# Layer-0 merge phase: staging buffers and step schedule of the background scan that bounds the layer-1 input weights

A Trainium2 kernel in Tile, reviewed for correctness before it was run.

## The reference

~~~python
import jax, jax.numpy as jnp
from jax import lax
import numpy as np
D_MODEL = 1024
BATCH = 1
SEQ = 512
DEPTH = 2
GRID_W = 64
CTX_LEN = 256
HEAD_DIM = 64
NA_HEADS = 8
NA_WIDTH = NA_HEADS * HEAD_DIM
WIN_R = 8
WIN_C = 16
GQA_Q_HEADS = 8
GQA_KV_HEADS = 2
GQA_GROUP = GQA_Q_HEADS // GQA_KV_HEADS
GQA_WIDTH = GQA_Q_HEADS * HEAD_DIM
GQA_KV_WIDTH = GQA_KV_HEADS * HEAD_DIM
Q_BLOCK = 128
ROPE_THETA = 10000.0
ROT_AXIS = HEAD_DIM // 2
EPS = 1e-6
SPLIT_SIZES = (NA_WIDTH, NA_WIDTH, GQA_KV_WIDTH, GQA_KV_WIDTH,
               NA_WIDTH, GQA_WIDTH, NA_WIDTH, GQA_WIDTH, D_MODEL, D_MODEL)
KV_COLS = 2 * NA_WIDTH + 2 * GQA_KV_WIDTH
IN_COLS = sum(SPLIT_SIZES)
kernel_name = "hybrid_na_gqa_prefix_dit"
def _split(p, sizes):
    outs, off = [], 0
    for s in sizes:
        outs.append(p[..., off:off + s])
        off += s
    return outs
def _rmsnorm(x, g):
    xf = x.astype(jnp.float32)
    y = xf * lax.rsqrt(jnp.mean(xf * xf, axis=-1, keepdims=True) + EPS)
    return (y * g.astype(jnp.float32)).astype(x.dtype)
def _rope_axis(x, pos):
    half = ROT_AXIS // 2
    inv = 1.0 / (ROPE_THETA ** (jnp.arange(half, dtype=jnp.float32) / half))
    ang = pos.astype(jnp.float32)[:, None] * inv[None, :]
    cos = jnp.cos(ang)[None, :, None, :].astype(x.dtype)
    sin = jnp.sin(ang)[None, :, None, :].astype(x.dtype)
    x1, x2 = x[..., :half], x[..., half:]
    return jnp.concatenate([x1 * cos - x2 * sin, x2 * cos + x1 * sin], axis=-1)
def _rope_2d(x, pos_row, pos_col):
    return jnp.concatenate([_rope_axis(x[..., :ROT_AXIS], pos_row),
                            _rope_axis(x[..., ROT_AXIS:], pos_col)], axis=-1)
def _attend(q, k, v):
    s = jnp.einsum('bqkgd,btkd->bkgqt', q, k).astype(jnp.float32) * (HEAD_DIM ** -0.5)
    p = jax.nn.softmax(s, axis=-1).astype(v.dtype)
    return jnp.einsum('bkgqt,btkd->bqkgd', p, v)
def _na_latent(q, k, v, kc, vc, rpb, rows):
    B = q.shape[0]
    wr = min(WIN_R, rows)
    qg = q.reshape(B, rows, GRID_W, NA_HEADS, HEAD_DIM)
    kg = k.reshape(B, rows, GRID_W, NA_HEADS, HEAD_DIM)
    vg = v.reshape(B, rows, GRID_W, NA_HEADS, HEAD_DIM)
    cols = np.arange(GRID_W)
    cs = np.clip(cols - WIN_C // 2, 0, GRID_W - WIN_C)
    col_idx_np = (cs[:, None] + np.arange(WIN_C)[None, :]).astype(np.int32)
    col_off_np = (col_idx_np - cols[:, None] + (WIN_C - 1)).astype(np.int32)
    rws = np.arange(rows)
    rs = np.clip(rws - wr // 2, 0, rows - wr)
    row_idx_np = (rs[:, None] + np.arange(wr)[None, :]).astype(np.int32)
    row_off_np = (row_idx_np - rws[:, None] + (WIN_R - 1)).astype(np.int32)
    col_idx = jnp.asarray(col_idx_np)
    bias_all = rpb[:, row_off_np[:, :, None, None], col_off_np[None, None, :, :]]
    bias_all = jnp.transpose(bias_all, (1, 0, 3, 2, 4)).astype(jnp.float32)
    q_rows = jnp.transpose(qg, (1, 0, 2, 3, 4))
    scale = HEAD_DIM ** -0.5
    def row_block(args):
        qr, ridx, bias = args
        kb = jnp.take(kg, ridx, axis=1)
        vb = jnp.take(vg, ridx, axis=1)
        kw = jnp.take(kb, col_idx, axis=2)
        vw = jnp.take(vb, col_idx, axis=2)
        s_win = jnp.einsum('bchd,bicjhd->bhcij', qr, kw).astype(jnp.float32) * scale + bias[None]
        s_ctx = jnp.einsum('bchd,blhd->bhcl', qr, kc).astype(jnp.float32) * scale
        s = jnp.concatenate([s_win.reshape(B, NA_HEADS, GRID_W, wr * WIN_C), s_ctx], axis=-1)
        p = jax.nn.softmax(s, axis=-1).astype(v.dtype)
        p_win = p[..., :wr * WIN_C].reshape(B, NA_HEADS, GRID_W, wr, WIN_C)
        p_ctx = p[..., wr * WIN_C:]
        return (jnp.einsum('bhcij,bicjhd->bchd', p_win, vw)
                + jnp.einsum('bhcl,blhd->bchd', p_ctx, vc))
    out = lax.map(row_block, (q_rows, jnp.asarray(row_idx_np), bias_all))
    return jnp.transpose(out, (1, 0, 2, 3, 4)).reshape(B, rows * GRID_W, NA_WIDTH)
def _gqa_latent(q, k_all, v_all):
    B, S = q.shape[0], q.shape[1]
    nb = S // Q_BLOCK
    qb = q.reshape(B, nb, Q_BLOCK, GQA_KV_HEADS, GQA_GROUP, HEAD_DIM)
    qb = jnp.transpose(qb, (1, 0, 2, 3, 4, 5))
    out = lax.map(lambda qq: _attend(qq, k_all, v_all), qb)
    return jnp.transpose(out, (1, 0, 2, 3, 4, 5)).reshape(B, S, GQA_WIDTH)
def _merge(a_att, b_att, a_z, b_z, g_a, g_b, w_o_a, w_o_b, w_out):
    o_a = (a_att * jax.nn.silu(a_z)) @ w_o_a
    o_b = (b_att * jax.nn.silu(b_z)) @ w_o_b
    merged = jax.nn.sigmoid(g_a) * o_a + jax.nn.sigmoid(g_b) * o_b
    return merged @ w_out
def _layer(x, ctx, c, c_ctx, w_ada, b_ada, norm_g, w_in, q_norm_a, k_norm_a,
           q_norm_b, k_norm_b, rpb, w_o_a, w_o_b, w_out, pos_row, pos_col, update_ctx):
    B, S, _ = x.shape
    L = ctx.shape[1]
    rows = S // GRID_W
    mod_x = jax.nn.silu(c) @ w_ada + b_ada
    shift_x, scale_x, gate_x = jnp.split(mod_x[:, None, :], 3, axis=-1)
    mod_c = jax.nn.silu(c_ctx) @ w_ada + b_ada
    shift_c, scale_c, gate_c = jnp.split(mod_c, 3)
    hx = _rmsnorm(x, norm_g) * (1.0 + scale_x) + shift_x
    hc = _rmsnorm(ctx, norm_g) * (1.0 + scale_c) + shift_c
    px = hx @ w_in
    a_k, a_v, b_k, b_v, a_q, b_q, a_z, b_z, g_a, g_b = _split(px, SPLIT_SIZES)
    pc = hc @ (w_in if update_ctx else w_in[:, :KV_COLS])
    ca_k, ca_v, cb_k, cb_v = _split(pc[..., :KV_COLS], SPLIT_SIZES[:4])
    hs = lambda t, h: t.reshape(t.shape[0], t.shape[1], h, HEAD_DIM)
    qa = _rmsnorm(hs(a_q, NA_HEADS), q_norm_a)
    ka = _rmsnorm(hs(a_k, NA_HEADS), k_norm_a)
    va = hs(a_v, NA_HEADS)
    cka = _rmsnorm(hs(ca_k, NA_HEADS), k_norm_a)
    cva = hs(ca_v, NA_HEADS)
    a_att = _na_latent(qa, ka, va, cka, cva, rpb, rows)
    qb = _rope_2d(_rmsnorm(hs(b_q, GQA_Q_HEADS), q_norm_b), pos_row, pos_col)
    kb = _rope_2d(_rmsnorm(hs(b_k, GQA_KV_HEADS), k_norm_b), pos_row, pos_col)
    vb = hs(b_v, GQA_KV_HEADS)
    ckb = _rmsnorm(hs(cb_k, GQA_KV_HEADS), k_norm_b)
    cvb = hs(cb_v, GQA_KV_HEADS)
    k_all = jnp.concatenate([ckb, kb], axis=1)
    v_all = jnp.concatenate([cvb, vb], axis=1)
    b_att = _gqa_latent(qb, k_all, v_all)
    out_x = _merge(a_att, b_att, a_z, b_z, g_a, g_b, w_o_a, w_o_b, w_out)
    x_new = x + gate_x * out_x
    if update_ctx:
        _, _, _, _, c_aq, c_bq, c_az, c_bz, c_ga, c_gb = _split(pc, SPLIT_SIZES)
        cqa = _rmsnorm(hs(c_aq, NA_HEADS), q_norm_a)[:, :, :, None, :]
        c_a_att = _attend(cqa, cka, cva).reshape(B, L, NA_WIDTH)
        cqb = _rmsnorm(hs(c_bq, GQA_Q_HEADS), q_norm_b).reshape(
            B, L, GQA_KV_HEADS, GQA_GROUP, HEAD_DIM)
        c_b_att = _attend(cqb, ckb, cvb).reshape(B, L, GQA_WIDTH)
        out_c = _merge(c_a_att, c_b_att, c_az, c_bz, c_ga, c_gb, w_o_a, w_o_b, w_out)
        ctx = ctx + gate_c * out_c
    return x_new, ctx
def setup_inputs(seed: int = 0) -> dict:
    key = jax.random.key(seed)
    ks = jax.random.split(key, 16)
    f32 = jnp.float32
    nrm = lambda k, shape, s: jax.random.normal(k, shape, f32) * s
    return {
        "x": nrm(ks[0], (BATCH, SEQ, D_MODEL), 1.0),
        "c": nrm(ks[1], (BATCH, D_MODEL), 1.0),
        "ctx": nrm(ks[2], (BATCH, CTX_LEN, D_MODEL), 1.0),
        "c_ctx": nrm(ks[3], (D_MODEL,), 1.0),
        "w_ada": nrm(ks[4], (DEPTH, D_MODEL, 3 * D_MODEL), D_MODEL ** -0.5),
        "b_ada": nrm(ks[5], (DEPTH, 3 * D_MODEL), 0.02),
        "norm_g": 1.0 + nrm(ks[6], (DEPTH, D_MODEL), 0.05),
        "w_in": nrm(ks[7], (DEPTH, D_MODEL, IN_COLS), D_MODEL ** -0.5),
        "q_norm_a": 1.0 + nrm(ks[8], (DEPTH, HEAD_DIM), 0.05),
        "k_norm_a": 1.0 + nrm(ks[9], (DEPTH, HEAD_DIM), 0.05),
        "q_norm_b": 1.0 + nrm(ks[10], (DEPTH, HEAD_DIM), 0.05),
        "k_norm_b": 1.0 + nrm(ks[11], (DEPTH, HEAD_DIM), 0.05),
        "rpb": nrm(ks[12], (DEPTH, NA_HEADS, 2 * WIN_R - 1, 2 * WIN_C - 1), 0.1),
        "w_o_a": nrm(ks[13], (DEPTH, NA_WIDTH, D_MODEL), NA_WIDTH ** -0.5),
        "w_o_b": nrm(ks[14], (DEPTH, GQA_WIDTH, D_MODEL), GQA_WIDTH ** -0.5),
        "w_out": nrm(ks[15], (DEPTH, D_MODEL, D_MODEL), D_MODEL ** -0.5),
    }
def reference(x, c, ctx, c_ctx, w_ada, b_ada, norm_g, w_in, q_norm_a, k_norm_a,
              q_norm_b, k_norm_b, rpb, w_o_a, w_o_b, w_out):
    S = x.shape[1]
    t = jnp.arange(S, dtype=jnp.int32)
    pos_row = t // GRID_W
    pos_col = t % GRID_W
    for l in range(DEPTH):
        x, ctx = _layer(x, ctx, c, c_ctx, w_ada[l], b_ada[l], norm_g[l], w_in[l],
                        q_norm_a[l], k_norm_a[l], q_norm_b[l], k_norm_b[l], rpb[l],
                        w_o_a[l], w_o_b[l], w_out[l], pos_row, pos_col,
                        l < DEPTH - 1)
    return x
_drawn_inputs = setup_inputs
def setup_inputs(seed=0):
    import zlib
    import numpy as np
    out = dict(_drawn_inputs(seed))
    spreads = {}
    factors = {'b_ada': 3.645,
     'norm_g': 3.98,
     'q_norm_a': 8.0,
     'k_norm_a': 8.0,
     'q_norm_b': 8.0,
     'k_norm_b': 8.0,
     'rpb': 8.0}
    for name, (base, spread) in spreads.items():
        noise = np.random.default_rng([zlib.crc32(name.encode()), seed]).standard_normal(out[name].shape)
        drawn = base * np.exp(spread * noise) if base else spread * noise
        out[name] = __import__('jax').numpy.asarray(drawn.astype(out[name].dtype))
    for name, factor in factors.items():
        out[name] = (out[name] * factor).astype(out[name].dtype)
    return out
~~~

## The kernel before

This version deadlocked:

~~~text
DeadlockException: Deadlock detected!
Tile xt1_1241_6387 (needed by I-6391, InstDMACopy from kernel.py::1104) is waiting for a slot of tag 'extra' of pool 'mrg0' (bufs=1); all of that tag's slots are held by wb_1200_6038.
Tile rawb_1303_6682 (needed by I-6683, InstDMACopy from kernel.py::265) is waiting for a slot of tag 'rawb' of pool 'mrg0' (bufs=4); all of that tag's slots are held by rawb_1293_6626, rawb_1295_6631, rawb_1297_6636, rawb_1301_6677.
Tile t1_1308_6722 (needed by I-6723, InstTensorTensor from kernel.py::1115) is waiting for a slot of tag 't1' of pool 'mrg0' (bufs=2); all of that tag's slots are held by t1_1292_6623, t1_1300_6674.
Tile raw_1400_7178 (needed by I-7179, InstDMACopy from kernel.py::368) is waiting for a slot of tag 'wlo' of pool 'wp' (bufs=8); all of that tag's slots are held by wlo_1318_6763, wlo_1321_6769, wlo_1324_6775, wlo_1327_6781, wlo_1330_6787, wlo_1333_6793, wlo_1336_6799, wlo_1339_6805.
Tile raw_2094_10642 (needed by I-10643, InstDMACopy from kernel.py::383) is waiting for a slot of tag 'raw' of pool 'wp' (bufs=3); all of that tag's slots are held by raw_2059_10487, raw_2062_10493, raw_2091_10636.
Tile psx_1379_7060 (needed by I-7061, InstMatmult from kernel.py::402) is waiting for a slot of tag 'x' of pool 'psx_1192' (bufs=5); all of that tag's slots are held by psx_1307_6697, psx_1340_6807, psx_1347_6845, psx_1361_6941, psx_1370_7001.
[cut]
~~~

Parts that the change does not touch are left out, as marked.

~~~python
from contextlib import ExitStack
import concourse.bass as bass
import concourse.tile as tile
from concourse import mybir
from concourse._compat import with_exitstack
F32 = mybir.dt.float32
F32R = mybir.dt.float32r
BF16 = mybir.dt.bfloat16
F16 = mybir.dt.float16
AF = mybir.ActivationFunctionType
ALU = mybir.AluOpType
AX = mybir.AxisListType.X
DM = 1024
NLAT = 512
NCTX = 256
NTOK = NLAT + NCTX
HD = 64
GRID_W = 64
ROWS = 8
KT = DM // 128
EPS = 1e-6
NEG = -1.0e30
NP_NA = (8, 8)
NH_NA = 4
STAGE_T = (1, 2)
NP_GQ = (2, 4)
NH_GQ = (3, 4)
NT_NA = 2
P_LOG = 9.7
V_UP = 2.0 ** 14
NA_ACT = (1, 3)
P_UP = 2.0 ** 14
SPLIT_POOL = (1, 3)
GATES = (3, 3)
PRE_NA, PRE_GQ = 1, 2
ON_PE, ON_DVE = mybir.EngineType.PE, mybir.EngineType.DVE
ON_ACT, ON_POOL, ON_SP = mybir.EngineType.Activation, mybir.EngineType.Pool, mybir.EngineType.SP
AT = (2, 3)
PARTS = ((0, 1), (1, 2), (2, 3), (3, 5), (5, 7), (7, 8))
PART_AT = (0, 0, 1, 2, 3, 5)
TURN = (0, 2)
AKG, YB = ((0, 1, 2), (3, 4, 5)), 5
WT = (0, 1)
XB, RX = 6, 2
C_AK, C_AV, C_BKV, C_AQ, C_BQ, C_AZ, C_BZ, C_GA, C_GB = (
# ... lines 46 to 50 left out
class Parts:
    def __init__(self, pool, own):
        self.pool, self.own = pool, own
    def tile(self, shape, dtype, tag, name, bufs):
        if tag in self.own:
            return self.own[tag]
        return self.pool.tile(shape, dtype, tag=tag, name=name, bufs=bufs)
@with_exitstack
def hybrid_kernel(es: ExitStack, tc, x, ctx, cvec, w_ada, w_ada0, small, gvec, w_in, w_o_a, w_o_b, w_out,
                  bias_int, bias_edge, rope, ident_d, out):
    nc = tc.nc
    V, S, G, T = nc.vector, nc.scalar, nc.gpsimd, nc.tensor
    cp = es.enter_context(tc.tile_pool(name="cp", bufs=1))
    bigp = es.enter_context(tc.tile_pool(name="bigp", bufs=9))
    wp = es.enter_context(tc.tile_pool(name="wp", bufs=8))
    sp = es.enter_context(tc.tile_pool(name="sp", bufs=3))
    ztp = es.enter_context(tc.tile_pool(name="ztp", bufs=2))
    drp = es.enter_context(tc.tile_pool(name="drp", bufs=1, space=bass.MemoryType.DRAM))
# ... lines 69 to 72 left out
    def big(name):
        return bigp.tile([128, 3072], F32, tag="big", name=nm(name))
    pm = {}
    def ps_pool(stack, kind, bufs, cols):
        pool = tc.tile_pool(name=nm("ps" + kind), bufs=bufs, space=bass.MemoryType.PSUM, reuse_waits="tile")
# ... lines 78 to 90 left out
    def psw(n=512, kind="w"):
# ... lines 92 to 97 left out
        return pool.tile([128, cols], F32, tag=kind, name=nm("ps" + kind))[:, :n]
    x0, ctx0 = x[0], ctx[0]
    o_lat = out[0].rearrange("(r c) d -> c r d", c=GRID_W)
    xs1 = drp.tile([NLAT, DM], F32, name="xs1")
    zs = drp.tile([128, 4, NTOK], F32, name="zs")
    gd = [drp.tile([16, 128], F32, name=f"gd{i}") for i in range(2)]
    cd = drp.tile([16, 128], F32, name="cd")
    gs = [drp.tile([128, 4, NTOK], F32, name=f"gs{c}") for c in range(4)]
    def x_src(t):
        if t < 4:
            return x0[128 * t:128 * t + 128, :]
        return ctx0[(t - 4) * 128:(t - 3) * 128, :]
    es_n = ExitStack()
    open_ps(x=5)
    ident = cp.tile([128, 128], F32, name="ident")
    st_es = ExitStack()
    stp = st_es.enter_context(tc.tile_pool(name="stp", bufs=1))
    crow = stp.tile([16, 128], F32, name="crow")
    stg = stp.tile([68, 128], F32, name="stg")
    hx0 = [[big("hx") for _ in range(2)] for _ in range(2)]
    yT = [big("yT") for _ in range(2)]
    xts0, xe0 = [], []
    npool = es_n.enter_context(tc.tile_pool(name="nrm", bufs=2, reuse_waits="tile"))
    def load_x(t):
        xe = npool.tile([128, DM + 1], F32, tag="x", name=nm("x"), bufs=XB)
        G.memset(xe[:, DM:DM + 1], (DM * EPS) ** 0.5)
        xe0.append(xe)
        xts0.append(xe[:, 0:DM])
        nc.sync.dma_start(xts0[t], x_src(t))
    S.dma_start(ident, ident_d)
    S.dma_start(stg, small)
    load_x(0)
    nc.sync.dma_start(crow, cvec)
    load_x(1)
    ada_w, raw0 = {}, []
    def ada_load(k):
        w = (npool.tile([128, 2048], F32, tag="rawx", name=nm("rawx"), bufs=RX) if k % 2 == 0
             else big("rawy")[:, 0:2048])
        nc.sync.dma_start(w, w_ada0[k])
        ada_w[k] = w
    def raw_tile():
        return wp.tile([128, 512], F32, tag="raw", name=nm("raw"), bufs=3)
    def load_raw(k):
        raw0.append(raw_tile())
        nc.sync.dma_start(raw0[k], w_in[0][128 * k:128 * k + 128, C_AK:C_AK + 512])
    for k in range(3):
        ada_load(k)
        load_raw(k)
        if k < 2:
            load_x(2 * k + 2)
            load_x(2 * k + 3)
    ada_load(3)
    ehalf = cp.tile([128, 32], F32, name="ehalf")
    G.memset(ehalf[:, 0:24], -0.5)
    cth = stp.tile([16, 128], F32, name="cth")
    csl = stp.tile([16, 128], F32, name="csl")
    asum = cp.tile([128, 24, 2, 2], F32, name="asum")
    scol = stp.tile([128, 8, 32], F32, name="scol")
    gcol = cp.tile([128, 68], F32, name="gcol")
    bsc = cp.tile([128, 2, 8], F32, name="bsc")
    g32 = cp.tile([128, 2, 8], F32, name="g32")
    zero = stp.tile([128, 256], F32, name="zero")
    V.memset(zero, 0.0)
    S.activation(cth, zero[0:16, 0:128], AF.Tanh)
    V.memset(scol, 0.0)
    def wake(n, cols):
        pt = psw(512, "t")
        for i in range(n):
            T.matmul(pt[:, :cols], zero[:, 0:128], zero[:, :cols], start=True, stop=True)
    def tanh():
        S.activation(cth, crow, AF.Tanh, scale=0.5)
    def silu():
        V.scalar_tensor_tensor(csl, cth, 1.0, crow, ALU.add, ALU.mult)
        V.tensor_scalar(csl, csl, 0.5, None, ALU.mult)
    def silu_b():
        pt = psw(16, "t")
        T.transpose(pt, csl, ident[0:16, 0:16])
        V.tensor_copy(scol[:, :, 0:2], pt.rearrange("p (v k) -> p k v", v=2))
    def constants():
        pt = psw(68, "t")
        T.transpose(pt, stg, ident[0:68, 0:68])
        V.tensor_copy(gcol, pt)
        V.tensor_scalar(bsc, gcol[:, 0:32].rearrange("p (l a k) -> p l a k", l=2, a=2)[:, :, 1, :], 1.0, None, ALU.add)
        V.tensor_scalar(g32, gcol[:, 32:48].rearrange("p (l k) -> p l k", l=2), 32.0, None, ALU.mult)
    modc = cp.tile([128, 2, 2, 16], F32, name="modc")
    s_w, dq = ehalf[:, 24:28], ehalf[:, 28:31]
    def bound_steps(a, b, pool, space):
        n = b - a
        sums = pool.tile([128, n + 1], F32, tag="wsum", name=nm("wsum"), bufs=1)
        def piece(i):
            return space[:, 768 * (i % 4):768 * (i % 4) + 672]
        def load(i):
            k, c = i // 8, 672 * (i % 8)
            G.dma_start(piece(i), w_in[1][128 * k:128 * k + 128, c:c + 672])
        def step(i):
            if i == a:
                for j in range(a, min(a + 4, b)):
                    load(j)
                return
            m = i - 1
            behind(ON_ACT, lambda: S.activation(piece(m), piece(m), AF.Abs, accum_out=sums[:, m - a:m - a + 1]))
            if m + 4 < b:
                load(m + 4)
        def done():
            if a:
                V.tensor_copy(sums[:, n:n + 1], s_w[:, 2:3])
            V.tensor_reduce(s_w[:, 2:3], sums[:, 0:n + (a > 0)], AX, ALU.max)
        return [lambda i=i: step(i) for i in range(a, b + 1)] + [done]
    def bound_done():
        shrink(s_w[:, 2:3], s_w, s_w[0:1, 3:4], 1.0)
    def scale_mod(pool):
        m = modc[:, 1].rearrange("p a b -> p (a b)")
        t = pool.tile([128, 32], F32, tag="mabs", name=nm("mabs"), bufs=1)
        s_h = pool.tile([128, 4], F32, tag="s_h", name=nm("s_h"), bufs=1)
        S.activation(t, m, AF.Abs, accum_out=s_h[:, 2:3])
        shrink(s_h[:, 2:3], s_h, s_h[0:1, 3:4], 1.0)
        V.tensor_scalar(m, m, s_h[:, 0:1], None, ALU.mult)
        V.tensor_tensor(dq[:, 0:1], s_h[:, 1:2], s_w[:, 1:2], ALU.mult)
        V.tensor_tensor(dq[:, 2:3], s_h[:, 0:1], s_w[:, 0:1], ALU.mult)
        V.tensor_scalar(dq[:, 1:2], dq[:, 0:1], 0.5, None, ALU.mult)
    def mod_finish(l, sums, k0, k1):
        n = k1 - k0
        sh, sc = modc[:, l, :, k0:k1], modc[:, l, :, 8 + k0:8 + k1]
        row = lambda a: a.unsqueeze(1).to_broadcast([128, 2, n])
        V.tensor_tensor(sh, sums[:, 0].rearrange("p k v -> p v k"), row(gcol[:, 16 * l + k0:16 * l + k1]), ALU.add)
        if n == 1:
            V.scalar_tensor_tensor(sc, sums[:, 1].rearrange("p k v -> p v k"), bsc[:, l, k0:k1],
                                   row(g32[:, l, k0:k1]), ALU.add, ALU.mult)
        else:
            V.tensor_tensor(sc, sums[:, 1].rearrange("p k v -> p v k"), row(bsc[:, l, k0:k1]), ALU.add)
            V.tensor_tensor(sc, sc, row(g32[:, l, k0:k1]), ALU.mult)
    ada_row = []
    def ada_part(q):
        k0, k1 = PARTS[q]
        m = k1 - k0
        pt = psw(256 * m, "t")
        ws = [(ada_w[k].rearrange("p (i n) -> p i n", n=256 * m), i) for k in range(k0, k1) for i in range(8 // m)]
        for i, (w, c) in enumerate(ws):
            j = i % 4
            T.matmul(pt[32 * j:32 * j + 32], scol[:, i, :], w[:, c, :], start=i < 4, stop=i > 3)
        def rest():
            row = npool.tile([128, 512], F32, tag="row", name=nm("row"), bufs=1)
            S.copy(row[:, :256 * m], pt)
            ada_row.append(row)
        return rest
    def ada_turn(q):
        k0, k1 = PARTS[q]
        m = k1 - k0
        row = ada_row.pop()
        pt = psw(256 * m, "t")
        for f in range(2 * m):
            T.transpose(pt[:, 128 * f:128 * f + 128], row[:, 128 * f:128 * f + 128], ident)
        def rest():
            sums = npool.tile([128, 2, 2, 2], F32, tag="sums", name=nm("sums"))
            V.tensor_reduce(sums.rearrange("p a f v -> p (a f) v") if m == 2 else sums[:, :, 0],
                            pt.rearrange("p (f j v) -> p f v j", f=2 * m, j=4)[:, :, 0:2, :], AX, ALU.add)
            mod_finish(0, sums[:, :, 0:m], k0, k1)
        return rest
    def ada_steps(l, tiles, halves, nv, pool, queue=None):
        cb = {}
        def load(h):
            cb[h] = pool.tile([128, 2, 512], F32, tag="cb", name=nm("cb"), bufs=1)
            for v in range(nv):
                src = cd[8 * v + 4 * h:8 * v + 4 * h + 4].rearrange("k p -> (k p)").unsqueeze(0)
                nc.sync.dma_start(cb[h][:, v, :], src.to_broadcast([128, 512]))
        def load_tile(h, i):
            cb["w"] = pool.tile([128, 512], F32, tag="rawb", name=nm("rawb"), bufs=4 if queue else 2)
            (queue or nc.sync).dma_start(cb["w"], w_ada[l, h, i])
        def dot(h, i, v):
# ... lines 267 to 269 left out
            o = w if v == nv - 1 else pool.tile([128, 512], BF16, tag="junk", name=nm("junk"), bufs=1)
# ... lines 271 to 276 left out
    def ada_sum(a, b, nv):
        s = sp.tile([128, b - a, 2], F32, tag="as", name=nm("as"), bufs=1)
# ... lines 279 to 282 left out
    def ada_gate(l, nv, pool):
        g = sp.tile([128, 2, 8], F32, tag="ag", name=nm("ag"), bufs=1)
# ... lines 285 to 290 left out
        gt = pool.tile([16, 128], F32, tag="agt", name=nm("agt"), bufs=1)
        S.copy(gt[0:n], pt[0:n, 0:128])
        nc.sync.dma_start(gd[l][0:n], gt[0:n])
    def make_hx(l, t, xt, hx, pool):
        full = pool.tile([128, 8, 128], F32, tag="full", name=nm("full"), bufs=1)
        ss = sp.tile([128, 1], F32, tag="ss1", name=nm("ss1"))
# ... lines 297 to 299 left out
        y = pool.tile([128, DM], F32, tag="y", name=nm("y"), bufs=2)
        V.tensor_scalar(y, xt, ss, None, ALU.mult)
        hp["late"] += [lambda h=h: turn_hx(l, t, y, h, hx, pool) for h in range(2)]
    def turn_hx(l, t, y, h, hx, pool):
        v = 0 if t < 4 else 1
        full = pool.tile([128, 4, 128], F32, tag="half", name=nm("half"), bufs=2)
# ... lines 306 to 315 left out
    def start_ss(t):
        junk = npool.tile([128, DM + 1], F32, tag="junk", name=nm("junk"), bufs=1)
        ss = npool.tile([128, 1], F32, tag="ss0", name=nm("ss0"), bufs=XB)
# ... lines 319 to 341 left out
    def split_hi(raw):
        hi = wp.tile([128, 512], F32R, tag="whi", name=nm("whi"), bufs=8)
        S.copy(hi, raw)
        return hi
    def split_lo(raw, hi, eng):
        lo = wp.tile([128, 512], F32R, tag="wlo", name=nm("wlo"), bufs=8)
        eng.tensor_tensor(lo, raw, F(hi), ALU.subtract)
        return hi, lo
    def raw_l1():
        return wp.tile([128, 512], F32, tag="wlo", name=nm("raw"), bufs=8)
    def split_scaled(raw, pool, x, bufs, eng):
        n = raw.shape[-1]
        pair = pool.tile([128, 512], F32, tag="whi" + x, name=nm("whi"), bufs=bufs).bitcast(F16)
# ... lines 355 to 362 left out
    def load_w(src, col0, n, nk, lo_eng, k0=0, own=None, bufs=8, scaled=False):
        pool, x = (wp, "") if own is None else (own, "x")
        res = []
        for k in range(k0, k0 + nk):
# ... lines 367 to 371 left out
            hi = pool.tile([128, 512], F32R, tag="whi" + x, name=nm("whi"), bufs=bufs)
            S.copy(hi[:, :n], raw[:, :n])
            lo = pool.tile([128, 512], F32R, tag="wlo" + x, name=nm("wlo"), bufs=bufs)
# ... lines 375 to 378 left out
    def load_w2(src, col0, nk, lo_eng, scaled=False):
        res = []
        for i in range(nk // 2):
# ... lines 382 to 388 left out
            hi = wp.tile([128, 512], F32R, tag="whi", name=nm("whi"), bufs=8)
            S.copy(hi, raw)
            lo = wp.tile([128, 512], F32R, tag="wlo", name=nm("wlo"), bufs=8)
# ... lines 392 to 414 left out
    def chan_proj(w, f, a, n0, n1, evac, late=0):
        ps = psw(n1 - n0)
        nk = len(w)
        wh = lambda k, i: w[k][i][:, 128 * f:128 * f + 128]
        act = lambda k, i: a(i, k)[:, n0:n1]
# ... lines 420 to 430 left out
    def behind(engine, fn, after=None):
        n = len(nc.cur_bb.bb.instructions)
        after = latest(engine, 1) if after is None else after
        fn()
        for i in nc.cur_bb.bb.instructions[n:]:
            if i.engine == engine:
                for last in after:
                    tc.add_manual_dep(i, last, mybir.DependencyInfo(
                        mybir.DependencyClass.NoSync, mybir.DependencyReason.DATA), reason="program order")
                after = [i.name]
    def turn_late(n):
        while len(hp["late"]) > n:
            behind(ON_PE, hp["late"].pop(0))
    def run(fill, n):
        for _ in range(min(n, len(fill))):
            fill.pop(0)()
    def open_heads(stack, name, bufs):
        hp["p"] = stack.enter_context(tc.tile_pool(name=name, bufs=bufs, reuse_waits="tile"))
        hp["sq"] = [hp["p"].tile([128, 8, HD + 1], F32, name=nm("sq"), bufs=1) for _ in range(2)]
# ... lines 450 to 462 left out
    def head_rstd(ps, nh):
        ss = sp.tile([128, 8], F32, tag="ss8", name=nm("ss8"))
# ... lines 465 to 493 left out
    def evac_na(dst, perm, g, bufs=2, copy=None):
        def f(t, ps):
            y = hp["p"].tile([128, 512], F32, tag="y", name=nm("y"), bufs=bufs)
# ... lines 497 to 517 left out
    def rope_heads(npair, ps, rs, ta, tb, dst, t):
        nh, n = 2 * npair, 128 * npair
        y = hp["p"].tile([128, 512], F32, tag="ry", name=nm("ry"), bufs=2)
        mul_heads(y[:, :n], ps, rs, nh)
        r = hp["p"].tile([128, n], F32, tag=f"rr{npair}", name=nm("rr"), bufs=4 if npair == 1 else 3)
# ... lines 523 to 531 left out
    def layer(l, hx, nxt, start):
# ... lines 533 to 537 left out
        W = w_in[l]
# ... lines 539 to 543 left out
        gk = cp.tile([128, 1], F32, name=nm("gk"))
# ... lines 545 to 549 left out
        def fill_chunks(col0, dst, spill, silu, eng):
            def evac(f, n0, n1, ps):
                if spill is None:
                    d = dst().rearrange("p (f n) -> p f n", f=4)[:, f, n0:n1]
                else:
                    d = ztp.tile([128, 512], F32, tag="zt", name=nm("zt"))[:, :n1 - n0]
# ... lines 556 to 571 left out
        def in_order(chunks, tie=False):
            res = [ld for ld, _ in chunks[:2]]
            for i, (_, pieces) in enumerate(chunks):
                res += pieces
                if i + 2 < len(chunks):
                    ld = chunks[i + 2][0]
                    res.append((lambda ld=ld: tied(ld)) if tie else ld)
# ... lines 579 to 585 left out
        def hilo_tiles(name):
            return [big(name + part).rearrange("p (f n) -> p f n", f=4) for part in "hl"]
        def hilo(src, dst, fs, lo_eng=G, parts=((0, ntok),)):
            sv = src.rearrange("p (f n) -> p f n", f=4)
# ... lines 590 to 609 left out
        def prepare():
            gated["a"] = hilo_tiles("ga")
            hilo(za, gated["a"], range(4))
            for c in (0, 2):
                tg[c] = big("tg")
                load_tg(c)
        def tg_part(c, f, n0, n1):
# ... lines 617 to 620 left out
        bgp_es = ExitStack()
        kav = big("ka").rearrange("p (j n) -> p j n", j=4)
        if first:
            w, pss = start()
# ... lines 625 to 629 left out
            def evac_ak(ts):
                n = 8 * len(ts)
                ss = sp.tile([128, 32], F32, tag="ss32", name=nm("ss32"), bufs=1)
                for i, t in enumerate(ts):
                    y = hp["p"].tile([128, 512], F32, tag="y", name=nm("y"), bufs=YB)
# ... lines 635 to 644 left out
        else:
# ... lines 646 to 651 left out
            bg = gate_steps((0, 1), hp["p"])
            run(bg, 1)
        per_bg = -(-len(bg) // (3 + qt))
        vf = big("vf").rearrange("p (t n) -> p t n", t=6)
        vab = big("va")
        va = vab.bitcast(F16).rearrange("p (t h q d) -> p t h q d", t=6, h=8, q=2)
        vsa = sp.tile([128, 4], F32, tag="vsa", name=nm("vsa"), bufs=1)
        vmx = sp.tile([128, 8], F32, tag="vmx", name=nm("vmx"), bufs=1)
# ... lines 660 to 671 left out
        for t in range(6):
# ... lines 673 to 678 left out
            if t > 2:
                run(bg, per_bg)
        qav = big("qa").rearrange("p (j n) -> p j n", j=4)
        w = load_w(W, C_AQ, 512, KT, mix_lo if first else vec_lo, own=hp["p"], scaled=not first)
        za = big("za")
        fill = fill_chunks(C_AZ, lambda: za, None, True, mix_lo) + fill_chunks(C_BZ, None, zs, True, mix_lo)
        gates = []
        for c in range(4):
            gates += g_chunks(c)
        fill = in_order(fill + gates[:n_na])
        run(fill, 2)
        for t in range(qt):
            tok_proj(w, 512, a_hx, t, evac_na(qav, True, gq, YB if first else 4))
            if t == 0:
                split_va()
            run(bg, per_bg)
        run(bg, len(bg))
        for i in range(PRE_NA * len(spans)):
            run(fill, 1)
            turn_late(1 if i == 0 else 0)
        turn_late(0)
        bgp_es.close()
        if True:
# ... lines 702 to 710 left out
            def transpose_split(blocks, n0=0, n1=512):
# ... lines 712 to 720 left out
                else:
                    hl = att["p"].tile([128, 1024], F16, tag="pt", name=nm("pt"), bufs=att["nt"])
# ... lines 723 to 726 left out
            def head_out(po, e, dst, eng=None, back=None):
                n = dst.shape[-1]
                m, o = 64 * e, 64 * (1 - e)
                t1 = att["p"].tile([128, 512], F32, tag="ho", name=nm("ho"), bufs=1)
# ... lines 731 to 738 left out
            def turned(p, n, out, eng):
                if att["w"] == 512 and n == 512:
                    h = att["p"].tile([128, 2, n], F16, tag="hc", name=nm("hc"), bufs=1)
                else:
                    h = att["p"].tile([128, 2, n], F16, tag="h", name=nm("h"), bufs=att["nh"])
# ... lines 744 to 758 left out
            def k_tile(e, zero):
                kh = att["p"].tile([128, 768], F32R, tag=f"kh{e}", name=nm("kh"), bufs=1)
                kl = att["p"].tile([128, 768], F32R, tag=f"kl{e}", name=nm("kl"), bufs=1)
# ... lines 762 to 773 left out
            def stage_q(src, e):
                n = 768 if first else 512
                qs = att["p"].tile([128, n], F32R, tag=f"qs{e}", name=nm("qs"), bufs=1)
# ... lines 777 to 786 left out
            def ctx_scores(q, kh, kl, ct, late=True):
# ... lines 788 to 791 left out
                mx = sp.tile([128, 2], F32, tag="mx", name=nm("mx"), bufs=8)
# ... lines 793 to 796 left out
                r = sp.tile([128, 2], F32, tag="r", name=nm("r"), bufs=8)
# ... lines 798 to 815 left out
            def p_tile():
                return att["p"].tile([128, att["w"]], F32, tag="p", name=nm("p"), bufs=att["np"])
            def ps_score(n=512):
                return psw(n, "s")
            def open_att(name, width, n_p, n_t, n_h):
                st = ExitStack()
                att["p"] = st.enter_context(tc.tile_pool(name=name, bufs=2, reuse_waits="tile"))
# ... lines 823 to 827 left out
            bint = att["p"].tile([128, 512], F32, tag="bint", name=nm("bint"), bufs=1)
            bedg = att["p"].tile([128, 512], F32, tag="bedg", name=nm("bedg"), bufs=1)
# ... lines 830 to 833 left out
            def load_bias(h):
                nc.sync.dma_start(bint[:, 0:256], bias_int[l, h])
                for i in range(2):
                    nc.sync.dma_start(bedg[64 * i:64 * i + 64, 128 * i:128 * i + 128],
                                        bias_edge[l, h, 64 * i:64 * i + 64])
            turns = big("ht").bitcast(F16)
            def na_scores(h, q, kh, kl):
                load_bias(h)
                ps_ = []
                ht = turns[:, 2048 * (h % 2):2048 * (h % 2) + 2048].rearrange("p (g n) -> p g n", g=4)
                for i in range(4):
# ... lines 845 to 858 left out
                    mx = sp.tile([128, 2], F32, tag="mx", name=nm("mx"), bufs=8)
                    V.tensor_tensor_reduce(p[:, :512], pss, bedg if i == 0 else bint, -1.0, 3e38,
                                           ALU.add, ALU.min, mx[:, 0:1])
                    r = sp.tile([128, 2], F32, tag="r", name=nm("r"), bufs=8)
# ... lines 863 to 867 left out
                    ps_.append(p)
                    run(att["bg"], 1)
                return ps_, ht
            def na_values(h, ps_):
# ... lines 872 to 892 left out
            def pipeline(fill, spread, scores_of, values_of, last=None, bg=[]):
                n = len(fill)
                prev = None
                for h in range(8):
                    att["bg"] = bg if h > 3 or pm["n"] == 1 else []
                    st = scores_of(h)
                    if prev is not None:
                        values_of(h - 1, prev)
                    run(fill, len(fill) - (n - n * min(h + 1, spread) // spread))
                    prev = st
                if last is not None:
                    run(fill, len(fill))
                    last()
                run(bg, len(bg))
                att["spare"] = True
                values_of(7, prev)
                run(fill, len(fill))
            akt = [k_tile(e, True) for e in range(2)]
            def na_first(h):
# ... lines 912 to 936 left out
            tabs = hp["p"].tile([128, 2, 2, 4, 64], F32, name=nm("tabs"), bufs=1)
            cosn = hp["p"].tile([128, 512], F32, tag="cosn", name=nm("cosn"), bufs=1)
            cosn = cosn.rearrange("p (a t n) -> p a t n", a=2, t=4)
            nc.sync.dma_start(cosn, rope)
            gbc = hp["p"].tile([128, 2, 64], F32, name=nm("gbc"), bufs=1)
# ... lines 942 to 948 left out
            vf = hp["p"].tile([128, 6, 128], F32, name=nm("vf"), bufs=1)
            vbig = big("vb")
            vb = vbig[:, 0:768].bitcast(F16).rearrange("p (t h q d) -> p t h q d", t=6, h=2, q=2)
            vs = vbig[:, 2944:2946]
            kbv = hp["p"].tile([128, 1, 768], F32, name=nm("kb"), bufs=1)
            gk = R(big("gk")).rearrange("p (a n) -> p a n", a=4)
            gkt = [(gk[:, 2 * e], gk[:, 2 * e + 1]) for e in range(2)]
            def evac_bkv(t, ps):
# ... lines 957 to 969 left out
            bg = gate_steps((0,), hp["p"]) if first else []
            wb = bound_steps(0, 28, hp["p"], big("wb")) if first else []
            w = load_w2(W, C_BKV, KT, mix_lo if first else vec_lo, not first)
            if not first:
# ... lines 974 to 984 left out
            for t in range(6):
                tok_proj(w, 256, a_hx, t, evac_bkv)
                if t == 2:
                    behind(ON_DVE, lambda: make_tabs(0))
                run(bg, 1)
                run(wb, 2)
            hp["lag"] = 2
            qbv = big("qb").rearrange("p (j n) -> p j n", j=4)
            fill = in_order(gates[n_na:] + o_chunks("a", prepare, evac_a), first)
            run(fill, 2)
            def evac_bq(t, ps):
                rs = head_rstd(ps, 8)
# ... lines 997 to 1000 left out
            for t in range(qt):
                tok_proj(w_q, 512, a_hx, t, evac_bq)
                run(bg, 2)
                run(wb, 3 if t < 5 else len(wb))
                if t == STAGE_T[0]:
                    split_vb()
                if t in STAGE_T:
                    e = STAGE_T.index(t)
                    stage_k(kbv[:, 0, :], e, gkt[e][0], gkt[e][1], True)
            zb = big("zb")
            for i in range(PRE_GQ * len(spans)):
                run(fill, 1)
                turn_late(1 if i == 0 else 0)
            bp_es.close()
            gq_es = open_att(f"gq{l}", 768, NP_GQ[l], 0, NH_GQ[l])
            open_ps(s=(2, 1024), v=(1, 512))
            if first:
                pm["v_for"] = (2,)
            nc.sync.dma_start(zb.rearrange("p (f n) -> p f n", f=4)[:, :, :ntok], zs[:, :, :ntok])
            V.memset(vbig[:, 2950:2951], -P_LOG)
            lift = vbig[:, 2950:2951].to_broadcast([128, 768])
            def gq_scores(q, kh, kl):
                ht = att["p"].tile([128, 4, 12, 128], F16, tag="ht", name=nm("ht"), bufs=2)
                r = att["p"].tile([128, 4], F32, tag="r4", name=nm("r4"), bufs=3)
                for i in range(4):
                    pss = ps_score(768)
                    scores(pss, q[:, 128 * i:128 * i + 128], kh, kl,
                           [(0, 512, cut(0, 512)), (512, 256, cut(512, 768))])
                    p = p_tile()
                    mx = sp.tile([128, 2], F32, tag="mx", name=nm("mx"), bufs=8)
                    V.tensor_tensor_reduce(p, pss, lift, -1.0, 3e38, ALU.add, ALU.min, mx[:, 0:1])
                    S.activation(p, pss, AF.Exp, bias=mx[:, 0:1], accum_out=r[:, i:i + 1])
                    turned(p, 768, ht[:, i], G if i in SPLIT_POOL else V)
                    run(att["bg"], 1)
                return ht, r
            def gq_values(h, st):
                ht, r = st
                e, kv = h % 2, h // 4
                def vsl(t):
                    return vb[:, t, kv].rearrange("p q d -> p (q d)")
                dst = zb.rearrange("p (f n) -> p f n", f=4)[64 * e:64 * e + 64, h // 2, 0:512]
                divide(psw(512, "t"), r, e, dst, vs[:, 1:2])
                po = psw(512, "t")
                pv = po.rearrange("p (i n) -> p i n", i=4)
                for k in range(6):
                    T.matmul(pv, vsl(k), ht[:, :, k, :], start=k == 0, stop=False)
                    T.matmul(pv, vsl(k), ht[:, :, 6 + k, :], start=False, stop=k == 5)
                head_out(po, e, dst, V if h == 7 else G)
                return vsl
            def gq_first(h):
                kh, kl = gkt[h // 4]
                q = stage_q(qbv[:, h // 2, :], h % 2)
                ht = gq_scores(q, kh, kl)
                if not first:
                    return ht, None
                if h % 2 == 0:
                    ct = vbig[:, 2432:2944].bitcast(F16).rearrange("p (a i k n) -> p a i k n", a=2, i=2, k=2)
                else:
                    ct = att["p"].tile([128, 2, 2, 2, 128], F16, tag="ct", name=nm("ct"), bufs=1)
                return ht, ctx_scores(q, kh, kl, ct)
            def early():
                for c in (1, 3):
                    tg[c] = big("tg")
                    load_tg(c)
                gated["b"] = hilo_tiles("gb")
                hilo(zb, gated["b"], range(3))
            own = {"cb": vbig[:, 1152:2176].rearrange("p (v n) -> p v n", v=2),
                   "junk": vbig[:, 2176:2432].bitcast(BF16)}
            bg = gate_steps((1,), Parts(att["p"], own)) if first else []
            pipeline(fill, 8, gq_first, values_of(zb, gq_values, vs[:, 1:2], True), early, bg)
            gq_es.close()
        with tc.tile_pool(name=f"mrg{l}", bufs=1, reuse_waits="tile") as mp:
            open_ps(x=5)
            extra = lambda name: mp.tile([128, 3072], F32, tag="extra", name=nm(name))
            gv = mp.tile([128, nv, DM], F32, tag="gate", name=nm("gate"), bufs=1)
            for v in range(nv):
                src = gd[l][8 * v:8 * v + 8].rearrange("k p -> (k p)").unsqueeze(0)
                nc.sync.dma_start(gv[:, v, :], src.to_broadcast([128, DM]))
            hilo(zb, gated["b"], [3], V, spans)
            mg = []
            def evac_b(f, n0, n1, ps):
                a, b = tg_part(0, f, n0, n1), tg_part(1, f, n0, n1)
                V.scalar_tensor_tensor(b, b, 1.0, ps, ALU.add, ALU.mult)
                V.tensor_tensor(a, a, b, ALU.add)
                hi, lo = [m[:, f % 4, n0:n1] for m in mg[f // 4]]
                S.copy(R(hi), a)
                V.tensor_tensor(R(lo), a, hi, ALU.subtract)
            chunks = o_chunks("b", None, evac_b)
            chunks[0][0]()
            wb = bound_steps(28, 64, mp, extra("wb")) + [bound_done] if first else []
            for i in range(4):
                if i < 3:
                    chunks[i + 1][0]()
                if i % 2 == 0:
                    mg.append(hilo_tiles("m"))
                for piece in chunks[i][1]:
                    piece()
                    run(wb, 1)
            nt = 6 if first else 4
            xv = [a.rearrange("p (t n) -> p t n", t=3) for a in (big("xt0"), extra("xt1"))]
            xts = []
            for t in range(nt):
                xt = xv[t // 3][:, t % 3, :]
                nc.sync.dma_start(xt, x_src(t) if first else xs1[128 * t:128 * t + 128, :])
                xts.append(xt)
            a_m = lambda part, k: R(mg[k // 4][part][:, k % 4, :])
            bg = ada_steps(1, range(16), (1,), 2, mp, G) + [lambda: ada_mod(1), lambda: scale_mod(mp)] if first else []
            run(bg, 1)
            per_bg = -(-len(bg) // nt)
            for n in range(2):
                w = load_w(w_out[l], 512 * n, 512, KT, mix_lo)
                def evac_o(t, ps, n=n):
                    cs = slice(512 * n, 512 * n + 512)
                    t1 = mp.tile([128, 512], F32, tag="t1", name=nm("t1"), bufs=2)
                    V.tensor_tensor(t1, ps, gv[:, 0 if t < 4 else 1, cs], ALU.mult)
                    xt = xts[t]
                    V.tensor_tensor(xt[:, cs], xt[:, cs], t1, ALU.add)
                    if not first:
                        nc.sync.dma_start(o_lat[16 * t:16 * t + 16][:, :, cs], xt[:, cs])
                    elif n == 1:
                        if t < 4:
                            G.dma_start(xs1[128 * t:128 * t + 128, :], xt)
                        late.append(lambda: make_hx(1, t, xt, nxt(), mp))
                late = []
                if first and n == 1:
                    hp["lag"] = 2
                for t in range(nt):
                    if not first and n == 1 and t == nt - 1:
                        break
                    tok_proj(w, 512, a_m, t, evac_o)
                    run(bg, per_bg)
                    if first:
                        run(wb, 4)
                    run(late, len(late))
                turn_late(0)
            if not first:
                for c0, c1 in ((0, 256), (256, 512)):
                    ws = [(hi[:, c0:c1], lo[:, c0:c1]) for hi, lo in w]
                    cs = slice(512 + c0, 512 + c1)
                    ps = psw(c1 - c0)
                    tok_mm(ps, ws, c1 - c0, a_m, nt - 1, 0, KT)
                    t1 = mp.tile([128, 512], F32, tag="t1", name=nm("t1"), bufs=2)[:, :c1 - c0]
                    V.tensor_tensor(t1, ps, gv[:, 0, cs], ALU.mult)
                    xt = xts[nt - 1]
                    V.tensor_tensor(xt[:, cs], xt[:, cs], t1, ALU.add)
                    (nc.sync if c0 else S).dma_start(o_lat[16 * nt - 16:16 * nt][:, :, cs], xt[:, cs])
    def in_turn(fn):
        for e in (ON_PE, ON_DVE, ON_ACT, ON_POOL, ON_SP):
            fn = lambda e=e, fn=fn: behind(e, fn)
        fn()
    def start():
        w, pss, later = [], [], list(range(3, 6))
        def prod(k, t, part=None):
            if len(pss) <= t:
                pss.append(psw())
            hi, lo = [R(hx_k(hx0, i, k)[:, 128 * t:128 * t + 128]) for i in range(2)]
            if part != 1:
                T.matmul(pss[t], hi, w[k][0], start=k == 0, stop=False)
                T.matmul(pss[t], hi, w[k][1], start=False, stop=False)
            if part != 0:
                T.matmul(pss[t], lo, w[k][0], start=False, stop=k == KT - 1)
        def body():
            half1, los = [], []
            def split_w(k, hi):
                w.append(split_lo(raw0[k], hi, V))
                if k + 3 < KT:
                    load_raw(k + 3)
            wake(6, 256)
            norm0 = start_ss(0)
            tanh()
            half1.append(norm0())
            silu()
            norm1 = start_ss(1)
            silu_b()
            constants()
            out0 = start_turn(0, 0)
            wake(1, 128)
            row0 = ada_part(0)
            out0(S.copy)
# ... lines 1180 to 1300 left out
    def nxt():
        if not hx1:
            hx1.extend([big("hx").bitcast(F16).rearrange("p (k n) -> p k n", k=8) for _ in range(2)])
        return hx1
    layer(0, hx0, nxt, start)
    layer(1, hx1, None, None)
_INS = ['x', 'ctx', 'cvec', 'w_ada', 'w_ada0', 'small', 'gvec', 'w_in', 'w_o_a', 'w_o_b', 'w_out',
        'bias_int', 'bias_edge', 'rope', 'ident']
_OUTS = [((1, 512, 1024), 'float32')]
# ... lines 1310 to 1349 left out
def kernel(**inputs):
# ... lines 1351 to 1358 left out
    for name in _INS:
        a = _np.ascontiguousarray(inputs[name])
        arrays[f"in_{name}_dram"] = a
        args.append(nc.dram_tensor(f"in_{name}_dram", a.shape, _mybir.dt.from_np(a.dtype), kind="ExternalInput").ap())
    for i, (shape, dtype) in enumerate(_OUTS):
        dt = _mybir.dt.from_np(_np.dtype(dtype))
        args.append(nc.dram_tensor(f"out_{i}_dram", shape, dt, kind="ExternalOutput").ap())
    with _tile.TileContext(nc, schedule_with_timeline_sim=True) as tc:
        hybrid_kernel(tc, *args)
    r = _run(nc, [arrays], core_ids=[0])
    got = tuple(r.results[0][f"out_{i}_dram"] for i in range(len(_OUTS)))
    return got[0]
~~~

## The change

The kernel scans all 64 pieces of layer 1's `w_in` in the background of layer 0, takes the largest row sum of absolute values within a piece, and derives from it a scale for the fp16 weight splits of layer 1. The change divides the part done in the merge phase into two scans. Pieces 28 to 45 stream through the merge pool's `extra` tile and are finished before that slot goes to the residual rows `xt1`. Pieces 46 to 63 stream through a tile of the `big` pool while the output projection runs, and each scan keeps its own column of sums.

~~~diff
--- before.py
+++ after.py
@@ -182,9 +182,9 @@
     modc = cp.tile([128, 2, 2, 16], F32, name="modc")
     s_w, dq = ehalf[:, 24:28], ehalf[:, 28:31]
     def bound_steps(a, b, pool, space):
         n = b - a
-        sums = pool.tile([128, n + 1], F32, tag="wsum", name=nm("wsum"), bufs=1)
+        sums = pool.tile([128, n + 1], F32, name=nm("wsum"), bufs=1)
         def piece(i):
             return space[:, 768 * (i % 4):768 * (i % 4) + 672]
         def load(i):
             k, c = i // 8, 672 * (i % 8)
@@ -1086,9 +1086,9 @@
                 S.copy(R(hi), a)
                 V.tensor_tensor(R(lo), a, hi, ALU.subtract)
             chunks = o_chunks("b", None, evac_b)
             chunks[0][0]()
-            wb = bound_steps(28, 64, mp, extra("wb")) + [bound_done] if first else []
+            wb = bound_steps(28, 46, mp, extra("wb")) if first else []
             for i in range(4):
                 if i < 3:
                     chunks[i + 1][0]()
                 if i % 2 == 0:
@@ -1096,8 +1096,11 @@
                 for piece in chunks[i][1]:
                     piece()
                     run(wb, 1)
             nt = 6 if first else 4
+            if first:
+                run(wb, len(wb))
+                wb = bound_steps(46, 64, mp, big("wb")) + [bound_done]
             xv = [a.rearrange("p (t n) -> p t n", t=3) for a in (big("xt0"), extra("xt1"))]
             xts = []
             for t in range(nt):
                 xt = xv[t // 3][:, t % 3, :]
~~~

## The check

The check is the build for the chip, then a run in the instruction-level simulator with its race detector on. The run must end, and the outputs must be finite and agree with the reference within bounds. The ways it can end:

A. it passes
B. a data race: two accesses to the same memory (SBUF, PSUM or DRAM) that nothing orders, a PSUM bank conflict among them
C. a semaphore race: a wait that different increments can meet, or an increment or clear that is not ordered with a wait and can change what the wait sees
D. deadlock or hang: instructions wait on each other for ever, whether the build finds the cycle, the simulator stops, or the run times out
E. NaN or inf turns up in an output or on the way
F. wrong values: finite, but they differ from the reference by more than the check allows
G. a read of memory that was never written or still holds another tile's data, or an access out of bounds
H. the build refuses the kernel: no space, an operand or instruction that the hardware rules do not allow, or a check of the builder such as low-precision accumulation
I. the chip stops the program with an error

## The review, before the run

**The old deadlock.** `extra` has one slot. The old scan held it with steps that ran inside the output projection, while `xt1` wanted it for the residual loads of that same projection. Now `run(wb, len(wb))` traces every remaining step of `bound_steps(28, 46, ...)` before `xt1` is first written. Those steps need only Pool-queue DMAs, ACT work and the two Vector instructions of `done`, nothing from `xt`. The `extra` cycle is closed.

**`big` slots (9).** In the second half of the merge chunks, by the visible code, there are two `gated["b"]`, two remaining `tg`, four `mg` and `xt0`: 9. The new `wb` gets a slot once the chunks drop `gated` and `tg`, which does not depend on `wb`. Afterwards there are four `mg`, `xt0`, `wb` and two `hx`: 8. No cycle found.

**Sums tiles.** Without a tag, each call appears to get a slot of its own. The two `sq` tiles with `bufs=1` rely on the same rule. Even with a shared slot, the first `done` is traced before the second scan's first write. Sizes are [128, 19] twice instead of [128, 37], so space is no worry.

**Piece indexing.** `768 * (i % 4)` plus 672 stays within 3072. Loads run four ahead, and Tile orders each reload after the `Abs` that reads the piece. `sums` columns 0 to 17 hold results, and column 18 carries the previous maximum through `V.tensor_copy(sums[:, n:n + 1], s_w[:, 2:3])`. The chain 0–28, 28–46, 46–64 is complete.

**Order of `bound_done` against `scale_mod`.** This place deserves the least trust.
- `s_w` is `ehalf[:, 24:28]`, and the only visible initialisation is `G.memset(ehalf[:, 0:24], -0.5)`. Columns 0 and 1 of `s_w` appear to be written only by `shrink` inside `bound_done`.
- `scale_mod` reads both: `V.tensor_tensor(dq[:, 0:1], s_h[:, 1:2], s_w[:, 1:2], ALU.mult)`, and `s_w[:, 0:1]` on the next line.
- The second scan has 19 steps (46 to 64 inclusive), then `done`, then `bound_done`: 21 entries. `run(wb, 4)` per trip consumes 4, 8, 12, 16 and 20 by t=4. Entry 21, `bound_done`, falls at n=0, t=5.
- `scale_mod` is the last entry of `bg`. `per_bg = -(-len(bg) // nt)` with `nt` = 6 empties `bg` no later than n=0, t=5, whatever its length.
- In each trip `run(bg, per_bg)` stands before `run(wb, 4)`. Hence `scale_mod` is traced before `bound_done` in every case.

Tile builds dependencies in trace order. The read therefore has no producer, and the later `shrink` write becomes a write-after-read. Since `cp` is a persistent pool, columns 24 and 25 are plausibly still the simulator's NaN fill. `dq` becomes NaN, and so does whatever layer 1 rescales with it. The old schedule seems to have had the same order, with its last entries also at t=5, but the deadlock hid it. Only an initialisation of `s_w` in omitted lines would save this.

**Races and semaphores.** All accesses go through Tile tiles. `behind` adds only NoSync program-order edges on the same engine. `s_w` and `dq` lie in one tracked tile, so their accesses are ordered, though in the wrong sequence. PSUM use is unchanged.

**Numerics.** A row-sum maximum is independent of how the scan is divided, so a correctly ordered scan would give the old scale.

The remaining doubt is the label: a NaN noticed as such, or an uninitialised read reported directly.

Chances: A 17%, B 2%, C 1%, D 8%, E 49%, F 4%, G 16%, H 2%, I 1%.

Forecast: E.

## The result

The version read memory that it had not written, or went out of bounds.

~~~text
RuntimeError: Attempt to read data for sbuf tensor ehalf_140 (id: 28) accessed memory that's uninitialized
~~~

## The repair

A later version passed the same check. Against the failing version:

~~~diff
--- before.py
+++ after.py
@@ -1125,21 +1125,21 @@
                             G.dma_start(xs1[128 * t:128 * t + 128, :], xt)
                         late.append(lambda: make_hx(1, t, xt, nxt(), mp))
                 late = []
                 if first and n == 1:
                     hp["lag"] = 2
                 for t in range(nt):
                     if not first and n == 1 and t == nt - 1:
                         break
                     tok_proj(w, 512, a_m, t, evac_o)
+                    if first:
+                        run(wb, 5)
                     run(bg, per_bg)
-                    if first:
-                        run(wb, 4)
                     run(late, len(late))
                 turn_late(0)
             if not first:
                 for c0, c1 in ((0, 256), (256, 512)):
                     ws = [(hi[:, c0:c1], lo[:, c0:c1]) for hi, lo in w]
                     cs = slice(512 + c0, 512 + c1)
                     ps = psw(c1 - c0)
                     tok_mm(ps, ws, c1 - c0, a_m, nt - 1, 0, KT)
                     t1 = mp.tile([128, 512], F32, tag="t1", name=nm("t1"), bufs=2)[:, :c1 - c0]
~~~

## Why

**The fault.** `scale_mod` is traced before `bound_done`, so it reads columns of `s_w` that nothing has written yet.

`s_w` is `ehalf[:, 24:28]`. The visible initialisation is `G.memset(ehalf[:, 0:24], -0.5)`, which ends at column 23, just before `s_w` begins. `scale_mod` reads `s_w[:, 1:2]` in the line that makes `dq[:, 0:1]`, and `s_w[:, 0:1]` in the line that makes `dq[:, 2:3]`.

The only visible producer of those two columns is `shrink(s_w[:, 2:3], s_w, s_w[0:1, 3:4], 1.0)` in `bound_done`. The body of `shrink` is not printed. `scale_mod` itself uses it on the new tile `s_h`, whose column 2 alone was written, and then reads columns 0 and 1. So `shrink` must fill those columns.

**The count.** `bound_steps(46, 64, ...)` returns 19 steps (46 to 64 inclusive) and `done`. With `bound_done` the list has 21 entries. In the output-projection loop `run(wb, 4)` consumes 4, 8, 12, 16 and 20 entries in the trips n=0, t=0 to 4. The 21st entry, `bound_done`, is traced in trip n=0, t=5.

`scale_mod` is the last entry of `bg`. With `nt` = 6 and `per_bg = -(-len(bg) // nt)`, `bg` is empty by the end of `run(bg, per_bg)` in t=5 at the latest. In each trip that call stands before `run(wb, 4)`. Whatever the length of `bg`, `scale_mod` comes first.

Tile orders conflicting accesses to the same memory as the code traces them. The read had no producer among the earlier instructions, and the later write could only be placed after it. The simulator met bytes of `ehalf` that were never written and stopped with the message that names `ehalf_140`.

**The repair.** It changes two things, and both move `bound_done` earlier against `scale_mod`:
- `run(wb, 5)` consumes 5, 10, 15, 20 and then the 21st entry, so `bound_done` falls in trip n=0, t=4.
- The call now stands before `run(bg, per_bg)`, so within a trip the scan goes first.

Any `bg` of 13 or more entries lasts at least five trips, so `scale_mod` is then traced in t=4 or t=5, after `bound_done` in both cases. The printed call covers 16 tiles plus two more entries, which suggests such a length, but the body of `ada_steps` is left out.

This is a cure: the producer now precedes the consumer, and no dummy initialisation was added. The repair touches nothing else. The `big("wb")` tile, the split at 46, the untagged `sums` tiles and the `extra` tile are the same in the passing version.

**Not settled.** Which of the two `s_w` reads raised the error is not shown. Whether one half of the repair would have been enough depends on the length of `bg`. If `scale_mod` falls in t=5, either the new order or the new count alone would put `bound_done` first. If it falls in t=4, both are needed. Neither half was run alone. Whether the deadlocked version had the same order is also open, because the number of its entries consumed by the pieces of `chunks` is not printed.

## On a chip

By the code, yes: the multiplications into `dq` would take whatever bytes those two columns of SBUF held, and the real factors would arrive only afterwards. The uses of `dq` and the body of `shrink` are left out, so how far the output would be off is not shown, and no run on a chip is shown.

## The review in hindsight

The review named the cause exactly but chose another letter. The deciding step was counting both lists against the loop: 21 entries at four per trip put `bound_done` in n=0, t=5, while `bg` empties no later and its call stands first.

The step that went wrong is "columns 24 and 25 are plausibly still the simulator's NaN fill. `dq` becomes NaN". It assumed that execution would go on past the read and that the fault would show first as a NaN. Its own sentence "The read therefore has no producer" described the earlier event: a Vector instruction directly reading bytes outside `G.memset(ehalf[:, 0:24], -0.5)`, with no earlier write to them. That read is the first event at which a checker can object, and the review gave it 16%.

A smaller flaw is the remark that the old schedule's last entries were "also at t=5". The number of pieces consumed in the chunk loop is not printed, so that cannot be counted from the code shown.

## What to carry to other kernels

When background work is kept in several lists that a loop drains at different rates, count for each list the trip in which its last entry is traced, and compare every producer in one list with its consumer in another. Within one trip, the order of the drain calls decides. Tile orders conflicting accesses to the same memory as they are traced, so a consumer traced too early reads whatever was there before. Check also which columns a partial memset leaves unwritten and whether each has its real producer traced before its first read, since a read of an unwritten column can be refused before any NaN shows. Widening the memset would only hide such an order fault: the consumer would then take the fill value.
